# A change to a kernel

A Trainium2 kernel in Tile. Each change is traced through the code before it is run; then its result is given, and at the end why.

## The inputs

From the reference program:

~~~python
D_MODEL = 1024
BATCH = 1
SEQ = 512
DEPTH = 1
DEC_BATCH = 1
DEC_SEQ = 256
PAST_LEN = 128
N_META = 16
N_ATT_HEADS = 8
ATT_DH = 64
ATT_DV = 2 * ATT_DH
ATT_QK = N_ATT_HEADS * 2 * ATT_DH
ATT_V = N_ATT_HEADS * ATT_DV
Q_BLOCK = 128
NUM_BUCKETS = 32
MAX_DISTANCE = 128
SSM_HEADS = 16
SSM_HEADDIM = 64
SSM_INNER = SSM_HEADS * SSM_HEADDIM
SSM_GROUPS = 2
SSM_STATE = 64
SSM_CONV = 7
SSM_CONV_DIM = SSM_INNER + 2 * SSM_GROUPS * SSM_STATE
CHUNK = 128
D_MIX = ATT_V + SSM_INNER
D_IN_PROJ = 2 * ATT_QK + ATT_V + SSM_INNER + SSM_CONV_DIM + 2 * SSM_HEADS
D_FF = 2816
EPS = 1e-6
kernel_name = "hymba_diffattn_ssd_macaron_encoder"
_first_inputs = setup_inputs
_narrow_inputs = setup_inputs
~~~

The reference program's inputs, by name, type and shape:

~~~text
x_prompt: float32 [1, 512, 1024]
x_sample: float32 [1, 256, 1024]
meta_tokens: float32 [16, 1024]
ffn1_norm_w: float32 [1, 1024]
ffn1_w_gate: float32 [1, 1024, 2816]
ffn1_w_up: float32 [1, 1024, 2816]
ffn1_w_down: float32 [1, 2816, 1024]
mix_norm_w: float32 [1, 1024]
w_in: float32 [1, 1024, 5408]
rel_bias: float32 [32, 8]
lambda_q1: float32 [1, 64]
lambda_k1: float32 [1, 64]
lambda_q2: float32 [1, 64]
lambda_k2: float32 [1, 64]
attn_subln_w: float32 [1, 128]
conv_w: float32 [1, 7, 1280]
conv_b: float32 [1, 1280]
dt_bias_fwd: float32 [1, 16]
dt_bias_bwd: float32 [1, 16]
a_log_fwd: float32 [1, 16]
a_log_bwd: float32 [1, 16]
ssm_d: float32 [1, 16]
ssm_norm_w: float32 [1, 1024]
w_out: float32 [1, 2048, 1024]
ffn2_norm_w: float32 [1, 1024]
ffn2_w_gate: float32 [1, 1024, 2816]
ffn2_w_up: float32 [1, 1024, 2816]
ffn2_w_down: float32 [1, 2816, 1024]
final_norm_w: float32 [1024]
~~~

## The kernel

This version passes the check below. Parts that the changes do not touch are left out, as marked.

~~~python
import math
from contextlib import ExitStack, contextmanager
import concourse.bass as bass
import concourse.tile as tile
from concourse import mybir
from concourse.masks import make_identity
F32 = mybir.dt.float32
F32R = mybir.dt.float32r
AF = mybir.ActivationFunctionType
ALU = mybir.AluOpType
PSUM = bass.MemoryType.PSUM
P = 128
D = 1024
KD = D // P
NMETA = 16
NPR = 512
NSA = 256
T1 = NMETA + NPR + NSA
T2 = NPR + NSA
# ... lines 20 to 23 left out
NH = 8
NSH = 16
SO = NMETA + NPR + 3
XW = SO + NMETA + NSA
# ... lines 28 to 35 left out
TBW = 912
# ... lines 37 to 42 left out
def body(tc, x_prompt, x_sample, meta_tokens, ffn1_norm_w, ffn1_w_gate, ffn1_w_up, ffn1_w_down,
# ... lines 44 to 47 left out
    V = nc.vector
    S = nc.scalar
    G = nc.gpsimd
    top = ExitStack()
    const = top.enter_context(tc.tile_pool(name="const", bufs=1))
    wp = top.enter_context(tc.tile_pool(name="wp", bufs=1))
    sm = top.enter_context(tc.tile_pool(name="sm", bufs=1))
    wk = top.enter_context(tc.tile_pool(name="wk", bufs=1))
    pp = top.enter_context(tc.tile_pool(name="pp", bufs=1, space=PSUM))
    dram = top.enter_context(tc.tile_pool(name="dram", bufs=1, space=bass.MemoryType.DRAM))
    def w3(n=XW + 1, dt=F32):
        return wk.tile([P, XW + 1], dt, tag="w3", name="w3", bufs=31)[:, :n]
    def row_u():
        return w3(T1, F32R)
    stretch = []
    def next_stretch(name):
        if stretch:
            stretch.pop().close()
        st = ExitStack()
        pool = st.enter_context(tc.tile_pool(name=name, bufs=1, reuse_waits="tile"))
# ... lines 68 to 78 stand in the diff
        return pp.tile([P, 512], F32, tag="mm", name="ps_mm", bufs=2)
    def ps_x():
        return pp.tile([P, 512], F32, tag="x", name="ps_x", bufs=2)
    def ps_s():
        return pp.tile([P, 2, 512], F32, tag="S", name="ps_s", bufs=2)
    turn = [0]
    def ps_any():
        turn[0] ^= 1
        return ps_mm() if turn[0] else ps_x()
    ident = const.tile([P, P], F32, name="ident")
    make_identity(nc, ident)
    ones = const.tile([P, P], F32, name="ones")
    V.memset(ones, 1.0)
    start = const.tile([P, 1], F32, name="start")
    S.activation(start, ones[:, 0:1], AF.Silu)
    HALF1 = [(0, T1 // 2), (T1 // 2, T1 // 2)]
# ... lines 95 to 101 stand in the diff
        jobs.append((key, "1", (len(raws_in),)))
        raws_in.append((src, k0, nk, c0, ncol))
    def plan_w8(key, src, c0, ncol=256):
        for k0 in (0, 4):
            plan_1((key, k0), src, k0, 4, c0, ncol)
    def plan_fast(key, src, c0):
        a = len(raws_in)
# ... lines 109 to 130 stand in the diff
    w_in0, w_out0 = w_in[0], w_out[0]
    plan_w8("x8", w_in0, 5120)
    W_IN_AT = {"x": 4096, "q": 0, "z": 3072}
    MIX_ORDER = [("x", 0), "dt"] + [("x", i) for i in (1, 2, 3)] + [(key, i) for key in "zq" for i in range(4)]
    for key in MIX_ORDER:
        if key == "dt":
            plan_w8("dt", w_in0, 5376, 32)
        else:
            plan_w8(key, w_in0, W_IN_AT[key[0]] + 256 * key[1])
    for pr in range(4):
        for key, at in (("v", 2048), ("k", 1024)) if pr == 0 else (("k", 1024), ("v", 2048)):
            plan_w8((key, pr), w_in0, at + 256 * pr)
    OUT_K = (8, 12, 0, 4)
# ... lines 144 to 150 stand in the diff
    @contextmanager
    def behind(ins):
        with ExitStack() as st:
            for i in ins:
                st.enter_context(tc.issue_after(i.ins))
            yield
    NRAW, NHL = 2, 4
    last_use = {r: j for j, (_, _, rs) in enumerate(jobs) for r in rs}
    class Weights:
        raw, ready = {}, {}
        n_dma = n_split = n_got = n_free = n_used = 0
        def dma(self):
            if self.n_dma >= len(raws_in):
                return
            src, k0, nk, c0, ncol = raws_in[self.n_dma]
            if self.n_dma in (2, 3):
                t = w4(D).rearrange("p (k f) -> p k f", k=4)
            else:
                t = wp.tile([P, 4, 256], F32, tag="wr", name="wr", bufs=NRAW)
# ... lines 170 to 175 left out
        def split(self):
            j = self.n_split
            key, kind, rs = jobs[j]
            while self.n_dma <= max(rs):
                self.dma()
            raw = [self.raw[r] for r in rs]
            hi = wp.tile([P, 4, 256], F32R, tag="wh", name="wh", bufs=NHL)
            lo = wp.tile([P, 4, 256], F32R, tag="wl", name="wl", bufs=NHL)
            if kind == "1":
                _, _, nk, _, ncol = raws_in[rs[0]]
                ins = split(hi[:, :nk, :ncol], lo[:, :nk, :ncol], raw[0][:, :nk, :ncol])
                if ncol == 32:
                    V.tensor_copy(hi[:, :nk, 32:64], lo[:, :nk, :32].bitcast(F32))
                self.ready[key] = [(hi[:, i, :], lo[:, i, :]) for i in range(nk)]
            else:
                ins = self.split_fast(key, kind, raw, hi, lo)
            for r in rs:
                if last_use[r] == j:
                    del self.raw[r]
                    self.n_used += 1
            self.n_split += 1
            while self.n_dma < max(self.n_used, 2) + NRAW and self.n_dma < len(raws_in):
                self.dma()
            return ins
        def split_fast(self, key, kind, raw, hi, lo):
            x, y = slice(0, P), slice(P, 2 * P)
            if kind == "c":
                ins = split(hi, lo, raw[0])
                self.ready[key] = [[(hi[:, i, c], lo[:, i, c]) for i in range(4)] for c in (x, y)]
                return ins
            hv, lv = (t.rearrange("p a b -> p (a b)").rearrange("p (s k f) -> p s k f", s=2, k=4) for t in (hi, lo))
# ... lines 207 to 221 stand in the diff
        def pump(self, most=1):
            while most and self.n_split < min(len(jobs), self.n_free + NHL):
                self.split()
                most -= 1
        def get(self, key):
            assert jobs[self.n_got][0] == key, (jobs[self.n_got][0], key)
            while self.n_split <= self.n_got:
                assert self.n_split < self.n_free + NHL
                self.split()
            self.n_got += 1
            return self.ready.pop(key)
        def get8(self, key):
            return self.get((key, 0)) + self.get((key, 4))
        def free(self, n):
            self.n_free += n
    W = Weights()
    agenda = []
    def later(gen):
        agenda.append(gen)
    def done(free=0):
        W.free(free)
        W.pump()
        for g in list(agenda):
            if next(g, None) is None:
                agenda.remove(g)
    def complete(gen):
        if gen in agenda:
            agenda.remove(gen)
            for _ in gen:
                pass
# ... lines 252 to 255 left out
    def mm3(ps, a, b, start, stop, onto=False):
        (ah, al), (bh, bl) = a, b
        nc.tensor.matmul(ps, ah, bh, start=start, stop=False, skip_group_check=onto)
        nc.tensor.matmul(ps, al, bh, start=False, stop=False, skip_group_check=onto)
        last_mm[0] = nc.tensor.matmul(ps, ah, bl, start=False, stop=stop, skip_group_check=onto)
    def cut(pair, a, b):
        return [x[:, a:b] for x in pair]
    def dense(ps, ws, m, xs, o, n, k0=0, k1=None):
        k = len(ws)
        for i in range(k0, k if k1 is None else k1):
            mm3(ps, cut(ws[i], m * P, (m + 1) * P), cut(xs[i], o, o + n), i == 0, i == k - 1)
    def rsqrt(v, name):
        shape = list(v.shape)
        r = small(shape, name + "r", 2)
        t = small(shape, name + "t")
        V.tensor_scalar(t.bitcast(I32), v.bitcast(I32), 1, None, ALU.logical_shift_right)
        V.tensor_scalar(r.bitcast(I32), t.bitcast(I32), -1.0, float(MAGIC), ALU.mult, ALU.add)
        for _ in range(3):
            V.tensor_tensor(t, r, v, ALU.mult)
            V.scalar_tensor_tensor(t, t, -0.5, r, ALU.mult, ALU.mult)
            V.scalar_tensor_tensor(r, t, 1.5, r, ALU.add, ALU.mult)
        return r
    def diags(r, tiles):
        dg = w3()
        for i, (j, n) in enumerate(tiles):
            V.tensor_scalar(dg[:n, i * P:i * P + n], ident[:n, :n], r[:n, j:j + 1], None, ALU.mult)
        return dg
    def bcast(dst, dg, tiles):
        ps = ps_x()
        c = 0
        for i, (_, n) in enumerate(tiles):
            nc.tensor.matmul(ps[:, c:c + n], ones[:n, :], dg[:n, i * P:i * P + n], start=True, stop=True)
            c += n
        S.copy(dst[:, :c], ps[:, :c])
    def add_sq(h, m, sums, new=w3):
        if m == 0:
            sums.append(new(h.shape[-1]))
            S.activation(sums[0], h, AF.Square)
        elif m < KD - 1:
            sq = new(h.shape[-1])
            S.activation(sq, h, AF.Square)
            G.tensor_tensor(sums[0], sums[0], sq, ALU.add)
        else:
            sums.append(new(h.shape[-1]))
            V.tensor_tensor(sums[1], h, h, ALU.mult)
    def tok_rstd(sums, n, tn, name):
        nt = n // tn
        ps = ps_x()
# ... lines 304 to 318 left out
    class Norm:
        def __init__(self, h, w, halves, tn, name):
            self.__dict__.update(h=h, w=w, halves=halves, tn=tn, name=name)
            self.u = None
            self.ss = {}
            self.chains = {}
        def after(self, m, hf):
            o, n = self.halves[hf]
            add_sq(self.h[m][:, o:o + n], m, self.ss.setdefault(hf, []))
            if m == KD - 1:
                self.chains[hf] = self.chain(o, n, self.ss[hf])
                later(self.chains[hf])
        def get(self, hf):
            for i in (range(2) if hf is None else (hf,)):
                complete(self.chains[i])
            return self.u
        def chain(self, o, n, ss):
            yield 1
            if self.u is None:
                self.u = new_u()
            tiles = [(j, self.tn) for j in range(n // self.tn)]
            r = tok_rstd(ss, n, self.tn, self.name)
            dg = diags(r, tiles)
            yield 1
            r_bc = w3(n)
            bcast(r_bc, dg, tiles)
            for k in range(0, KD, 2):
# ... lines 346 to 424 stand in the diff
            if not hf:
                self.B = [[], []]
                self.rb = w3(2 * n)
                self.T = {}
            u = self.B[hf]
            pairs = []
            tiles = [(j, self.tn) for j in range(n // self.tn)]
            r = tok_rstd(ss, n, self.tn, self.name)
            dg = diags(r, tiles)
            yield 1
            r_bc = self.rb[:, o:o + n]
            bcast(r_bc, dg, tiles)
            def two(t):
                return t[:, :n], t[:, n:2 * n]
            def normed(dst, k, c):
                V.scalar_tensor_tensor(dst, self.h[k][:, c:c + n], self.w[:, k:k + 1], self.rb[:, c:c + n],
                                       ALU.mult, ALU.mult)
            def halves_of(hi, lo, t):
                S.copy(hi, t)
                V.tensor_tensor(lo, t, hi.bitcast(F32), ALU.subtract)
            for k in range(KD):
                hi, lo = two(row_u())
# ... lines 447 to 455 left out
                halves_of(hi, lo, t)
                u.append((hi, lo))
# ... lines 458 to 465 left out
            for k in range(4):
                (t11, t12), (t21, t22) = (two(x) for x in pairs[k])
                V.tensor_tensor(t12, t11, t12, ALU.subtract)
                V.tensor_tensor(t22, t22, t12, ALU.add)
                V.tensor_tensor(t11, t11, t22, ALU.subtract)
                V.tensor_tensor(t21, t21, t22, ALU.subtract)
                for i, (key, t) in enumerate((("t2", t22), ("n1", t12), ("m3", t11), ("m4", t21))):
                    pair = two(f3(2 * n, F32R))
                    halves_of(*pair, t)
                    self.T.setdefault(key, []).append(pair)
# ... lines 476 to 508 stand in the diff
            B, T = norm.B, norm.T
            def prod(ps, n, ws, us, go_on=False):
                for i in range(4):
                    mm3(ps[:, :n], ws[i], cut(us[i], 0, n), i == 0 and not go_on, i == 3, go_on)
            def out(m, hf):
# ... lines 514 to 520 stand in the diff
                    split_g(m, o, n)
            def wget(kind):
                st[kind] = W.get(((f, "gu"[which], pr), kind))
            at = {}
            def p1():
# ... lines 526 to 536 stand in the diff
                prod(st["x"], n0, st["a"][0], B[0][:4])
                S.copy(at[m0, 0], st["x"][:, :n0])
                done(1)
            def p6():
                wget("b")
                prod(st["y"], n0, st["b"][0], T["t2"])
                V.tensor_tensor(at[m1, 0], at[m0, 0], st["y"][:, :n0], ALU.subtract)
                done()
            def p5():
                st["z"] = ps_mm()
                prod(st["z"], n1, st["b"][1], T["n1"])
                V.tensor_tensor(at[m1, 1], st["z"][:, :n1], at[m1, 0][:, :n1], ALU.add)
                done(1)
            def p2():
# ... lines 551 to 557 stand in the diff
                    split_g(m0, o0, n0)
                done()
# ... lines 560 to 571 stand in the diff
            def p4():
                prod(st["q"], n0, st["c"][1], T["m4"], True)
                V.tensor_tensor(at[m1, 0], st["q"][:, :n0], at[m1, 0], ALU.subtract)
                out(m1, 0)
                done(1)
            return [p1, p6, p5, p2, p7, p3, p4]
        def d_unit(ws, k0, m, part):
            o, n = part
            ps = ps_any()
            dense(ps[:, :n], ws, m % 2, [g_t[k0 + i] for i in range(len(ws))], o, n)
# ... lines 582 to 589 stand in the diff
                        for m in (2 * cp, 2 * cp + 1):
                            d_unit(ws, k0, m, halves[i])
# ... lines 592 to 611 stand in the diff
                    if late:
                        late()
                    for step in steps[1:6]:
# ... lines 615 to 622 stand in the diff
    fr_d = dram.tile([NH, P, NREL], F32, name="fr_d")
    h1 = [w3(T1) for _ in range(KD)]
    toks = [(meta_tokens, NMETA, 0)]
    toks += [(x_prompt[0, i * P:(i + 1) * P, :], P, NMETA + i * P) for i in range(NPR // P)]
    toks += [(x_sample[0, i * P:(i + 1) * P, :], P, NMETA + NPR + i * P) for i in range(NSA // P)]
    prm1 = small([8, P], "prm1")
    S.dma_start(out=prm1, in_=ffn1_norm_w[0].rearrange("(k p) -> k p", p=P))
    xt = []
    def load_x(i):
        src, n, c = toks[i]
        t = w4(D)
        nc.sync.dma_start(out=t[:n], in_=src)
        xt.append(t)
    for i in range(3):
        load_x(i)
    for i in (3, 5):
        W.dma()
        W.dma()
        load_x(i)
        load_x(i + 1)
    n1w = const.tile([P, 8], F32, name="n1w")
    u1 = new_u()
    rms1 = w3(T1)
    PARTS = [(0, NMETA + 2 * P), (NMETA + 2 * P, 2 * P), (NMETA + 4 * P, 2 * P)]
    def put(j, c, n):
        hi, lo = cut(u1[j], c, c + n)
        src = h1[j][:, c:c + n]
        a = S.activation(hi, src, AF.Copy, scale=n1w[:, j:j + 1])
        return a, V.scalar_tensor_tensor(lo, src, n1w[:, j:j + 1], hi.bitcast(F32), ALU.mult, ALU.subtract)
    def put_h(eng, j, ps, c, n):
        if eng:
            return S.copy(h1[j][:, c:c + n], ps)
        return V.tensor_copy(h1[j][:, c:c + n], ps)
    def flip(ps, j, i):
        n = toks[i][1]
        nc.tensor.transpose(ps, xt[i][:n, j * P:(j + 1) * P], ident[:n, :n])
    def squares(tiles):
        ss = small([P, 4], "xss", 2)[:, :len(tiles)]
        V.memset(ss, 1.0)
        junk = w4(D)
        for a, i in enumerate(tiles):
            n = toks[i][1]
            ins = S.activation(junk[:n], xt[i][:n], AF.Square, accum_out=ss[:n, a:a + 1])
            yield ss, ins
    def first_norm(tiles, ss):
        n = len(tiles)
        v = small([P, 4], "xv", 2)[:, :n]
        V.tensor_scalar(v, ss, 1.0 / D, EPS, ALU.mult, ALU.add)
        at = [(a, toks[i][1]) for a, i in enumerate(tiles)]
        dg = diags(rsqrt(v, "xr"), at)
        yield 1
        bcast(rms1[:, toks[tiles[0]][2]:], dg, at)
        yield 1
    def take_x(b, ins):
        i0 = 2 * b + 1
        c = toks[i0][2]
        with behind(ins + [last_mm[0]]):
            pss = [ps_s().rearrange("p b (j t) -> p (b j) t", j=2) for _ in range(2)]
            for j in range(8):
# ... lines 682 to 691 left out
        with behind(ins):
            for ss, _ in squares([i0, i0 + 1]):
# ... lines 694 to 697 left out
    ps = ps_s()[:, 0, :]
# ... lines 699 to 704 left out
    for js in ((0, 1, 2), (3, 4, 5), (6, 7)):
        ps = (ps_x if js[0] == 3 else ps_mm)()
        at = [ps[:, C0 * i:C0 * i + C0] for i in range(len(js))]
# ... lines 708 to 715 left out
    with behind([a]):
        _, a = next(sq)
    with behind([a]):
        a, _ = W.split()
    ins = [a, ins]
    for js in (range(4), range(4, 8)):
        ps = ps_x() if js[0] else ps_s()[:, 0, :]
# ... lines 723 to 735 left out
    with behind(ins):
        next(chain)
        W.split()
        after_x = list(W.split())
    prm = small([P, P], "B", 4)
# ... lines 741 to 743 left out
    for src, n in rows:
        offs.append(o)
# ... lines 746 to 748 left out
    prmT = const.tile([P, P], F32, name="prmT")
    mixw, n2w, finw, ssmw, cbw = (prmT[:, a:a + n] for a, (_, n) in zip(offs, rows))
    subw = const.tile([P, 1], F32, name="subw")
    dvec = const.tile([P, 8], F32, name="dvec")
    dtb = const.tile([P, 32], F32, name="dtb")
# ... lines 754 to 759 stand in the diff
        for _ in range(30):
            yield 1
        V.memset(prm, 0.0)
        for (src, n), a in zip(rows, offs):
# ... lines 764 to 770 stand in the diff
        rep(dtb[:, 0:16], dt_bias_fwd[0], P)
# ... lines 772 to 780 stand in the diff
        nc.tensor.transpose(ps[:, :P], prm, ident)
# ... lines 782 to 790 stand in the diff
            V.tensor_copy(fv[:, lo + RLO:hi + RLO + 1], rbT[:, b:b + 1].to_broadcast([NH, hi - lo + 1]))
        yield 1
        nc.sync.dma_start(out=fv_d, in_=fv)
        yield 1
        for hd in range(NH):
            nc.sync.dma_start(out=fr_d[hd], in_=fv_d[hd].partition_broadcast(P))
            yield 1
# ... lines 798 to 811 stand in the diff
    q_d = dram.tile([NH, P, T2], F32, name="q_d")
    yg_d = dram.tile([KD, P, T2], F32, name="yg_d")
    att_d = dram.tile([NH, P, T2], F32, name="att_d")
    ar_d = dram.tile([2, NSH, T2], F32, name="ar_d")
    CH = [NMETA + P * c if c < 4 else SO + NMETA + P * (c - 4) for c in range(6)]
    tris = w3()
# ... lines 818 to 828 left out
    dt2 = w4(T1)
    sel = const.tile([64, 32], F32, name="sel")
# ... lines 831 to 847 left out
    def x_unit(ws, t, hf, free):
# ... lines 849 to 855 left out
        ps = ps_any()
# ... lines 857 to 860 left out
        else:
            S.copy(pad[:, 3 + HT:3 + HT + E0], ps[:, :E0])
            S.copy(pad[:, SO + 3 + NMETA:SO + 3 + NMETA + NSA], ps[:, E0:HT])
        done(free)
    def conv(t):
        pad = pads.pop(t)
        acc = w4(XW)
        S.activation(acc, pad[:, 0:XW], AF.Identity, bias=cbw[:, t:t + 1], scale=prmT[:, cw0 + t:cw0 + t + 1])
        for j in range(1, 7):
            cw = cw0 + 10 * j + t
            V.scalar_tensor_tensor(acc, pad[:, j:j + XW], prmT[:, cw:cw + 1], acc, ALU.mult, ALU.add)
            if j % 3 == 0:
                yield 1
        xbc[t] = w4(XW + 1) if t >= 8 else w3()
        S.activation(xbc[t][:, :XW], acc, AF.Silu)
    w8 = W.get8("x8"), W.get8(("x", 0))
    for hf in range(2):
        for i, t in enumerate((8, 9, 0, 1)):
            x_unit(w8[i // 2], t, hf, 2 * hf * (i % 2))
# ... lines 880 to 885 stand in the diff
        V.tensor_scalar(nega, nega, -1.0, None, ALU.mult)
        S.activation(lam2, lam2, AF.Exp)
        V.tensor_tensor(neglam, lam2[:, 1:2], lam2[:, 0:1], ALU.subtract)
        V.tensor_scalar(neglam, neglam, -LAM_INIT, None, ALU.add)
    def ssm_prep():
        rows3 = [w3() for _ in range(3)]
        def part(i, a, c):
            return rows3[i][:, a:a + 32 * c].rearrange("p (c h) -> p c h", h=32)
        dt, a, b = part(0, 0, 7), part(0, 224, 7), part(0, 448, 7)
        c_, lnd, asp = part(1, 0, 7), part(1, 224, 7), part(1, 448, 6)
        dec, cd = part(2, 0, 7), part(2, 224, 6)
        ps = ps_x()
# ... lines 898 to 933 left out
        ps = ps_x()
# ... lines 935 to 951 left out
    def tok_X(col, n):
        X = w4(D)
        ps = ps_s()
# ... lines 955 to 958 left out
    def tok_B(col, n):
        B = small([P, P], "B", 4)
        ps = ps_x()
# ... lines 962 to 970 left out
        ps = ps_s()
# ... lines 972 to 976 left out
    def seq(chunks, meta_col):
# ... lines 978 to 981 left out
        X, B = tok_X(meta_col, NMETA), tok_B(meta_col, NMETA)
        yield 1
        ps = states([(decayed(X, NMETA, 6, 0), B, NMETA)])
# ... lines 985 to 1018 left out
        for i, c in enumerate(chunks):
            col = CH[c]
            kk = 128 if i < L - 1 else 64
            X = Xs[c]
# ... lines 1023 to 1078 left out
        ws = W.get8(("v", pr))
# ... lines 1080 to 1114 left out
    def gated():
        r2_bc = w4(T2)
        for q, (a, o, n) in enumerate(SEQ):
            r = tok_rstd([ssm["ss", q]], n, P, "n2")
            yield 1
            tiles = [(j, P) for j in range(n // P)]
# ... lines 1121 to 1141 left out
    for key in MIX_ORDER[2:]:
        kind, pr = key
        ws = W.get8(key)
        for m in range(2):
# ... lines 1146 to 1153 left out
            for hf, (o, n) in enumerate(REAL):
                ps = ps_mm()
                dense(ps[:, :n], ws, m, um(), o, n)
                dst = r[:, o - NMETA:o - NMETA + n]
# ... lines 1158 to 1161 left out
    for _ in v_units(0):
# ... lines 1163 to 1165 left out
    NS = NMETA + NPR
    def k_units(pr):
        ws = W.get8(("k", pr))
        for m in range(2):
            kh = [w3(NK, F32R) for _ in range(2)]
            kt[2 * pr + m] = kh
            for hf, (o, n) in enumerate(HALF1):
# ... lines 1173 to 1176 left out
                for step in range(2):
                    for c in range(2):
                        a, b = slice(64 * c, 64 * c + 64), slice(64 - 64 * c, 128 - 64 * c)
                        for s0, s1, d0 in ((0, n, 0),) if hf == 0 else ((0, NS - o, o), (NS - o, n, NS + NMETA)):
                            dst = kh[c][:, d0:d0 + s1 - s0]
# ... lines 1182 to 1191 left out
    nf = FastNorm([None] * KD, n2w, HALF2, P, "nf")
# ... lines 1193 to 1199 left out
    def prep_y(k):
        load_y(k)
        load_y(k + 1)
        pair = xo[8 + k] = [row_u()[:, :T2] for _ in range(2)]
        split(*pair, raws.pop(k))
    def prep_att(hd):
        if hd in att_sb:
            raw = att_sb.pop(hd)
        else:
            raw = w4(T2)
            nc.sync.dma_start(out=raw, in_=att_d[hd])
        pair = xo[hd] = [row_u()[:, :T2] for _ in range(2)]
        ps = ps_s()
        for q in range(6):
            nc.tensor.transpose(ps[:, q // 3, (q % 3) * P:(q % 3 + 1) * P], raw[:, q * P:(q + 1) * P], ident)
        hi, lo = (x.rearrange("p (b t) -> p b t", b=2) for x in pair)
        S.activation(hi, ps[:, :, :384], AF.Copy, scale=subw[:, 0:1])
        V.scalar_tensor_tensor(lo, ps[:, :, :384], subw[:, 0:1], hi.bitcast(F32), ALU.mult, ALU.subtract)
    def o_unit(ws, part, m, hf, free):
# ... lines 1219 to 1222 left out
        ps = ps_mm() if part < 3 else ps_any()
        k0 = OUT_K[part]
        dense(ps[:, :n], ws, m % 2, [xo[k0 + k] for k in range(4)], o, n)
        dst = h2[m][:, o:o + n]
# ... lines 1227 to 1231 left out
        for cp in range(KD // 2):
# ... lines 1233 to 1245 left out
        for pr in range(1, 4):
# ... lines 1247 to 1250 left out
        for part in range(3):
            yield from out_units(part)
    filler = fill()
    def unit(n=1):
        for _ in range(n):
            next(filler, None)
    def scores(tb, qh, kh, i, c):
        nk = NS if i < 4 else NMETA + NSA
        nb, w = (2, nk // 2) if i < 4 else (1, nk)
        k0 = 0 if i < 4 else NS
        ps = ps_s()
# ... lines 1262 to 1266 left out
    def softmax_a(tb, qh, kh, i, A, s0s):
# ... lines 1268 to 1276 left out
        dst = A[i]
        pss = [scores(tb, qh, kh, i, c) for c in range(2)]
        for c in range(2):
            e = es[c]
            V.tensor_tensor_reduce(
                out=e[:, :nk].rearrange("p (b w) -> p b w", b=nb), in0=pss[c][:, :nb, :w],
                in1=tb[:, x0:x0 + nk].rearrange("p (b w) -> p b w", b=nb),
                scale=-1.0, scalar=3.0e38, op0=ALU.add, op1=ALU.min, accum_out=nmx[:, c:c + 1])
# ... lines 1285 to 1292 left out
    def load_q(hd):
        tb = tb_t[hd] = w4(TBW)
        src = fr_d[hd]
# ... lines 1296 to 1298 left out
        for c in range(2):
            lo = w3(T2, F32R)
            for d in range(2):
                nc.sync.dma_start(out=lo[64 * d:64 * d + 64].bitcast(F32), in_=q_d[hd, 64 * c:64 * c + 64, :])
            hi = w3(T2, F32R)
# ... lines 1304 to 1306 left out
        ps = ps_s()
# ... lines 1308 to 1331 left out
    for _ in range(8):
        unit()
        steps("k")
    for _ in side:
# ... lines 1336 to 1338 left out
    for hd in range(NH):
        pr, hm = divmod(hd, 2)
        A = []
# ... lines 1342 to 1358 left out
        for (q0, nq, tiles) in ((0, 4, [(c, n, j) for j, (c, n) in enumerate(KTILES[:5])]),
                                (4, 2, [(0, NMETA, 0), (NMETA, P, 5), (NMETA + P, P, 6)])):
# ... lines 1361 to 1381 left out
    for _ in filler:
# ... lines 1383 to 1385 left out
    ws = {}
    for hf in range(2):
# ... lines 1388 to 1391 left out
    h2l = [h2[m] for m in range(KD)]
    ssf = {}
    LAST = [(0, NPR), (NPR, NSA)]
    def final(m, hf):
# ... lines 1396 to 1398 left out
        S.activation(hs, hs, AF.Identity, scale=finw[:, m:m + 1])
        if m == KD - 1:
            later(finish(hf))
    def finish(hf):
        o, n = LAST[hf]
        for _ in range(1 if hf else 3):
            yield 1
        r = tok_rstd(ssf[hf], n, P, "no")
        for q in range(n // P):
            j = o // P + q
            ob = w4(D)
# ... lines 1410 to 1414 left out
            for k in range(KD):
                nc.tensor.transpose(pss[k // 4][:, k % 4 * P:k % 4 * P + P], h2l[k][:, j * P:(j + 1) * P], ident)
            if hf:
                V.tensor_scalar(ob[:, 512:], pss[1], r[:, q:q + 1], None, ALU.mult)
                S.activation(ob[:, :512], pss[0], AF.Copy, scale=r[:, q:q + 1])
            elif q % 2:
                V.tensor_scalar(ob.rearrange("p (b f) -> p b f", b=2), both_b, r[:, q:q + 1], None, ALU.mult)
            else:
                S.activation(ob.rearrange("p (b f) -> p b f", b=2), both_b, AF.Copy, scale=r[:, q:q + 1])
# ... lines 1424 to 1430 stand in the diff
_INS = ['x_prompt', 'x_sample', 'meta_tokens', 'ffn1_norm_w', 'ffn1_w_gate', 'ffn1_w_up', 'ffn1_w_down',
        'mix_norm_w', 'w_in', 'rel_bias', 'lambda_q1', 'lambda_k1', 'lambda_q2', 'lambda_k2', 'attn_subln_w',
        'conv_w', 'conv_b', 'dt_bias_fwd', 'dt_bias_bwd', 'a_log_fwd', 'a_log_bwd', 'ssm_d', 'ssm_norm_w',
        'w_out', 'ffn2_norm_w', 'ffn2_w_gate', 'ffn2_w_up', 'ffn2_w_down', 'final_norm_w']
_OUTS = [((1, 512, 1024), 'float32'), ((1, 256, 1024), 'float32')]
def kernel(**inputs):
# ... lines 1437 to 1441 left out
    for name in _INS:
        a = _np.ascontiguousarray(inputs[name])
        arrays[f"in_{name}_dram"] = a
        args.append(nc.dram_tensor(f"in_{name}_dram", a.shape, mybir.dt.from_np(a.dtype), kind="ExternalInput").ap())
    for i, (shape, dtype) in enumerate(_OUTS):
        dt = mybir.dt.from_np(_np.dtype(dtype))
        args.append(nc.dram_tensor(f"out_{i}_dram", shape, dt, kind="ExternalOutput").ap())
# ... lines 1449 to 1452 left out
~~~

## The check

Each version is built for the chip and then run in the instruction-level simulator with its race detector on. The run must end, and the outputs must be finite and agree with the reference within bounds. A version can fail by a data race, a semaphore race, a deadlock, NaN or inf, wrong values, a read of memory that it has not written, or a refusal by the build. The simulator fills memory that was never written with NaN and refuses most reads of bytes that still belong to an earlier tile. Tile gives a tile its slot at its first write; tiles of one tag take their slots in the order in which the code first writes them, while other ready work may be reordered; a deadlock over slots is found when the kernel is built.

## Change 1, to the kernel above

~~~diff
--- before.py
+++ after.py
@@ -68,11 +68,17 @@
         stretch.append(st)
         stretch_pool[0] = pool
     stretch_pool = [None]
-    next_stretch("mix")
+    next_stretch("tokens")
     def w4(n=1056, dt=F32):
         return stretch_pool[0].tile([P, 1056], dt, tag="w4", name="w4", bufs=15)[:, :n]
     def f3(n, dt=F32):
         return stretch_pool[0].tile([P, XW + 1], dt, tag="f3", name="f3", bufs=18)[:, :n]
+    def f1_sum():
+        return stretch_pool[0].tile([P, T1], F32R, tag="f1s", name="f1s", bufs=12)
+    def f1_row():
+        return stretch_pool[0].tile([P, T1], F32R, tag="f1g", name="f1g", bufs=5)
+    def f1(n):
+        return stretch_pool[0].tile([P, T1], F32, tag="f1t", name="f1t", bufs=2)[:, :n]
     def small(shape, name, bufs=1):
         return sm.tile(shape, F32, tag=name, name=name, bufs=bufs)
     def ps_mm():
@@ -95,7 +101,7 @@
     HALF2 = [(0, T2 // 2), (T2 // 2, T2 // 2)]
     REAL = [(NMETA + o, n) for o, n in HALF2]
     NPAIR = KF // 2
-    BOUNDS = [0, 1, 3, 5, 7, 9, NPAIR]
+    GROUPS = {1: [0, 2, 3, 5, 7, 9, NPAIR], 2: [0, 1, 3, 5, 7, 9, NPAIR]}
     raws_in = []
     jobs = []
     def plan_1(key, src, k0, nk, c0, ncol):
@@ -109,22 +115,15 @@
         for kind, r in (("a", (a,)), ("b", (a, a + 1)), ("c", (a + 1,)), ("d", (a, a + 1))):
             jobs.append(((key, kind), kind, r))
         raws_in.extend((src, k0, 4, c0, 256) for k0 in (0, 4))
-    def plan_ffn_fast(f, wg, wu, wd):
-        for g in range(len(BOUNDS) - 1):
-            for pr in range(BOUNDS[g], BOUNDS[g + 1]):
+    def plan_ffn(f, wg, wu, wd):
+        bounds = GROUPS[f]
+        for g in range(len(bounds) - 1):
+            for pr in range(bounds[g], bounds[g + 1]):
                 for key, src in (("g", wg), ("u", wu)):
-                    (plan_fast if pr else plan_w8)((f, key, pr), src, pr * 256)
+                    (plan_fast if g else plan_w8)((f, key, pr), src, pr * 256)
             plan_down(f, wd, g)
-    def plan_ffn(f, wg, wu, wd):
-        for g in range(len(BOUNDS) - 1):
-            for i, pr in enumerate(range(BOUNDS[g], BOUNDS[g + 1])):
-                plan_w8((f, "g", pr), wg, pr * 256)
-                plan_w8((f, "u", pr), wu, pr * 256)
-                if i == 0 and g > 0:
-                    plan_down(f, wd, g - 1)
-        plan_down(f, wd, len(BOUNDS) - 2)
     def plan_down(f, wd, g):
-        k0, k1 = 2 * BOUNDS[g], 2 * BOUNDS[g + 1]
+        k0, k1 = 2 * GROUPS[f][g], 2 * GROUPS[f][g + 1]
         for cp in range(KD // 2):
             plan_1((f, "d", g, cp), wd, k0, k1 - k0, cp * 256, 256)
     plan_ffn(1, ffn1_w_gate[0], ffn1_w_up[0], ffn1_w_down[0])
@@ -144,7 +143,7 @@
     for part, k0 in enumerate(OUT_K):
         for cp in range(4):
             plan_1(("o", part, cp), w_out0, k0, 4, 256 * cp, 256)
-    plan_ffn_fast(2, ffn2_w_gate[0], ffn2_w_up[0], ffn2_w_down[0])
+    plan_ffn(2, ffn2_w_gate[0], ffn2_w_up[0], ffn2_w_down[0])
     def split(hi, lo, src):
         a = S.copy(hi, src)
         return a, V.tensor_tensor(lo, src, hi.bitcast(F32), ALU.subtract)
@@ -207,15 +206,15 @@
             if kind == "a":
                 ins = split(hv[:, 0], lv[:, 0], raw[0][:, :, x])
             else:
-                sums = stretch_pool[0].tile([P, 2 * 4 * P], F32, tag="sums", name="sums", bufs=1)
-                t = sums.rearrange("p (s k f) -> p s k f", s=2, k=4)
                 if kind == "b":
+                    sums = stretch_pool[0].tile([P, 2 * 4 * P], F32, tag="sums", name="sums", bufs=1)
+                    t = self.sums = sums.rearrange("p (s k f) -> p s k f", s=2, k=4)
                     V.tensor_tensor(t[:, 1], raw[0][:, :, y], raw[1][:, :, y], ALU.add)
                     V.tensor_tensor(t[:, 0], t[:, 1], raw[0][:, :, x], ALU.add)
                 else:
-                    V.tensor_tensor(t[:, 0], raw[0][:, :, x], raw[0][:, :, y], ALU.add)
-                    V.tensor_tensor(t[:, 1], raw[1][:, :, x], raw[1][:, :, y], ALU.add)
-                    V.tensor_tensor(t[:, 1], t[:, 0], t[:, 1], ALU.add)
+                    t, self.sums = self.sums, None
+                    V.tensor_tensor(t[:, 1], raw[0][:, :, x], raw[0][:, :, y], ALU.add)
+                    V.tensor_tensor(t[:, 0], t[:, 0], raw[1][:, :, x], ALU.add)
                 ins = split(hv, lv, t)
             self.ready[key] = [[(hv[:, q, i], lv[:, q, i]) for i in range(4)] for q in range(1 if kind == "a" else 2)]
             return ins
@@ -346,79 +345,12 @@
                 make_u(self.h, self.w, r_bc, o, o + n, self.u, (k, k + 1))
                 if k < KD - 2:
                     yield 1
-    def ffn(f, h, halves, u, after, first=None, last=None, rms=None):
-        g_t = {}
-        def gate_up(pr):
-            sg = {}
-            w = {}
-            parts = (first or halves) if pr == 0 else halves
-            end = len(parts) - 1
-            def unit(which, m, i):
-                o, n = parts[i]
-                if which not in w:
-                    w[which] = W.get8((f, "gu"[which], pr))
-                ps = ps_any()
-                dense(ps[:, :n], w[which], m, u(i if pr == 0 else None), o, n)
-                if which == 0:
-                    if i == 0:
-                        sg[m] = w3()
-                    t = sg[m][:, o:o + n]
-                    if rms is None:
-                        S.activation(t, ps[:, :n], AF.Silu)
-                    else:
-                        V.tensor_tensor(t, ps[:, :n], rms[:, o:o + n], ALU.mult)
-                        S.activation(t, t, AF.Silu)
-                        V.tensor_tensor(t, t, rms[:, o:o + n], ALU.mult)
-                else:
-                    if i == 0:
-                        g_t[2 * pr + m] = [w4(T1, F32R), w4(T1, F32R)]
-                    t = sg[m][:, o:o + n]
-                    V.tensor_tensor(t, ps[:, :n], t, ALU.mult)
-                    split(*cut(g_t[2 * pr + m], o, o + n), t)
-                done(2 if i == end and m else 0)
-            if pr == 0:
-                for i in range(len(parts)):
-                    for which in range(2):
-                        for m in range(2):
-                            unit(which, m, i)
-            else:
-                for which in range(2):
-                    for m in range(2):
-                        for i in range(len(parts)):
-                            unit(which, m, i)
-        def d_unit(ws, k0, m, part):
-            o, n = part
-            ps = ps_any()
-            dense(ps[:, :n], ws, m % 2, [g_t[k0 + i] for i in range(len(ws))], o, n)
-            dst = h[m][:, o:o + n]
-            V.scalar_tensor_tensor(dst, ps[:, :n], 0.5, dst, ALU.mult, ALU.add)
-        def down(g):
-            k0 = 2 * BOUNDS[g]
-            if g < len(BOUNDS) - 2:
-                for cp in range(KD // 2):
-                    ws = W.get((f, "d", g, cp))
-                    for m in (2 * cp, 2 * cp + 1):
-                        for i, part in enumerate(halves):
-                            d_unit(ws, k0, m, part)
-                            done(1 if m % 2 and i else 0)
-            else:
-                ws = {}
-                parts = last or halves
-                for i, part in enumerate(parts):
-                    for m in range(KD):
-                        if m % 2 == 0 and i == 0:
-                            ws[m // 2] = W.get((f, "d", g, m // 2))
-                        d_unit(ws[m // 2], k0, m, part)
-                        after(m, i)
-                        done(1 if m % 2 and i == len(parts) - 1 else 0)
-        ng = len(BOUNDS) - 1
-        for g in range(ng):
-            for i, pr in enumerate(range(BOUNDS[g], BOUNDS[g + 1])):
-                gate_up(pr)
-                if i == 0 and g > 0:
-                    down(g - 1)
-        down(ng - 1)
     class FastNorm(Norm):
+        def ready(self):
+            self.get(None)
+            self.B[1][:4] = [None] * 4
+        def over(self):
+            self.B = self.T = None
         def chain(self, o, n, ss):
             hf = int(o > 0)
             yield 1
@@ -476,33 +408,54 @@
                     if i == 1:
                         yield 1
                 yield 1
-    def ffn_fast(f, h, halves, norm, after, last):
+    def ffn(f, h, halves, norm, after, last, new_g, new_up, first, parts=None, rms=None, ended=None):
+        bounds = GROUPS[f]
         g_t = {}
         (o0, n0), (o1, n1) = halves
         sg = {}
         def split_g(m, o, n):
             if m not in g_t:
-                g_t[m] = [w3(T2, F32R), w3(T2, F32R)]
+                g_t[m] = [new_g(), new_g()]
             split(*cut(g_t[m], o, o + n), sg[m][:, o:o + n])
-        def first():
+        def act(t, src, o, n):
+            if rms is None:
+                S.activation(t, src, AF.Silu)
+            else:
+                V.tensor_tensor(t, src, rms[:, o:o + n], ALU.mult)
+                S.activation(t, t, AF.Silu)
+                V.tensor_tensor(t, t, rms[:, o:o + n], ALU.mult)
+        def plain(pr):
             ws = {}
-            for i, (o, n) in enumerate(halves):
+            pieces = (parts if pr == 0 else None) or halves
+            end = len(pieces) - 1
+            def unit(which, m, i):
+                o, n = pieces[i]
+                if which not in ws:
+                    ws[which] = W.get8((f, "gu"[which], pr))
+                ps = ps_any()
+                xs, c = first(i if pr == 0 else None, i)
+                dense(ps[:, :n], ws[which], m, xs, c, n)
+                if not i and not which:
+                    sg[2 * pr + m] = w3(h[0].shape[-1])
+                t = sg[2 * pr + m][:, o:o + n]
+                if which == 0:
+                    act(t, ps[:, :n], o, n)
+                else:
+                    V.tensor_tensor(t, ps[:, :n], t, ALU.mult)
+                    split_g(2 * pr + m, o, n)
+                done(2 if i == end and m else 0)
+            if pr == 0:
+                for i in range(len(pieces)):
+                    for which in range(2):
+                        for m in range(2):
+                            unit(which, m, i)
+            else:
                 for which in range(2):
-                    if not i:
-                        ws[which] = W.get8((f, "gu"[which], 0))
                     for m in range(2):
-                        ps = ps_any()
-                        norm.get(i)
-                        dense(ps[:, :n], ws[which], m, norm.B[i], 0, n)
-                        if not i and not which:
-                            sg[m] = w3(T2)
-                        t = sg[m][:, o:o + n]
-                        if which == 0:
-                            S.activation(t, ps[:, :n], AF.Silu)
-                        else:
-                            V.tensor_tensor(t, ps[:, :n], t, ALU.mult)
-                            split_g(m, o, n)
-                        done(2 if i and m else 0)
+                        for i in range(len(pieces)):
+                            unit(which, m, i)
+            for m in range(2):
+                del sg[2 * pr + m]
         def quad(which, pr):
             m0, m1 = 2 * pr, 2 * pr + 1
             st = {}
@@ -514,7 +467,7 @@
                 o, n = halves[hf]
                 t = at[m, hf]
                 if which == 0:
-                    S.activation(t, t, AF.Silu)
+                    act(t, t, o, n)
                 else:
                     s = sg[m][:, o:o + n]
                     V.tensor_tensor(s, s, t, ALU.mult)
@@ -526,11 +479,11 @@
                 wget("a")
                 if which == 0:
                     for m in (m0, m1):
-                        sg[m] = w3(T2)
+                        sg[m] = w3(h[0].shape[-1])
                         for hf, (o, n) in enumerate(halves):
                             at[m, hf] = sg[m][:, o:o + n]
                 else:
-                    ta, tb = f3(n0 + max(n0, n1)), f3(n1)
+                    ta, tb = new_up(2 * n0), new_up(n1)
                     at[m0, 0], at[m0, 1], at[m1, 0], at[m1, 1] = ta[:, :n0], ta[:, :n1], ta[:, n0:2 * n0], tb
                 S2 = ps_s()
                 st["x"], st["y"] = S2[:, 0], S2[:, 1]
@@ -551,7 +504,7 @@
                 wget("c")
                 prod(st["x"], n0, st["c"][0], B[0][4:], True)
                 if which == 0:
-                    S.activation(at[m0, 0], st["x"][:, :n0], AF.Silu)
+                    act(at[m0, 0], st["x"][:, :n0], o0, n0)
                 else:
                     s = sg[m0][:, o0:o0 + n0]
                     V.tensor_tensor(s, st["x"][:, :n0], s, ALU.mult)
@@ -560,12 +513,12 @@
             def p7():
                 wget("d")
                 st["q"] = ps_x()
-                prod(st["q"], n0, st["d"][0], T["m3"])
+                prod(st["q"], n0, st["d"][1], T["m3"])
                 V.tensor_tensor(at[m1, 1], st["q"][:, :n1], at[m1, 1], ALU.subtract)
                 out(m1, 1)
                 done()
             def p3():
-                prod(st["z"], n1, st["d"][1], B[1][4:], True)
+                prod(st["z"], n1, st["d"][0], B[1][4:], True)
                 V.tensor_tensor(at[m0, 1], st["z"][:, :n1], at[m1, 0][:, :n1], ALU.add)
                 out(m0, 1)
                 done(1)
@@ -582,8 +535,8 @@
             dst = h[m][:, o:o + n]
             V.scalar_tensor_tensor(dst, ps[:, :n], 0.5, dst, ALU.mult, ALU.add)
         def down(g):
-            k0 = 2 * BOUNDS[g]
-            if g < len(BOUNDS) - 2:
+            k0 = 2 * bounds[g]
+            if g < len(bounds) - 2:
                 for cp in range(KD // 2):
                     ws = W.get((f, "d", g, cp))
                     for i in (1, 0) if g else (0, 1):
@@ -592,20 +545,22 @@
                             done(1 if m % 2 and i == (0 if g else 1) else 0)
             else:
                 ws = {}
-                for i, part in enumerate(last):
+                pieces = last or halves
+                for i, part in enumerate(pieces):
                     for m in range(KD):
                         if m % 2 == 0 and i == 0:
                             ws[m // 2] = W.get((f, "d", g, m // 2))
                         d_unit(ws[m // 2], k0, m, part)
                         after(m, i)
-                        done(1 if m % 2 and i == len(last) - 1 else 0)
-        first()
-        norm.get(None)
+                        done(1 if m % 2 and i == len(pieces) - 1 else 0)
+            g_t.clear()
+        for pr in range(bounds[0], bounds[1]):
+            plain(pr)
+        norm.ready()
         down(0)
-        norm.B[1][:4] = [None] * 4
-        for g in range(1, len(BOUNDS) - 1):
+        for g in range(1, len(bounds) - 1):
             late = None
-            for pr in range(BOUNDS[g], BOUNDS[g + 1]):
+            for pr in range(bounds[g], bounds[g + 1]):
                 for which in range(2):
                     steps = quad(which, pr)
                     steps[0]()
@@ -615,8 +570,10 @@
                         step()
                     late = steps[6]
             late()
-            if g == len(BOUNDS) - 2:
-                next_stretch("end")
+            if g == len(bounds) - 2:
+                norm.over()
+                if ended:
+                    ended()
             down(g)
     h_d = dram.tile([KD, P, T2], F32, name="h_d")
     fv_d = dram.tile([NH, NREL], F32, name="fv_d")
@@ -754,6 +711,7 @@
     nega = const.tile([P, 32], F32, name="nega")
     lam2 = const.tile([P, 2], F32, name="lam2")
     neglam = const.tile([P, 1], F32, name="neglam")
+    rbT = const.tile([NH, 32], F32, name="rbT")
     def parameters():
         def rep(dst, src, n):
             nc.sync.dma_start(out=dst, in_=src.partition_broadcast(n))
@@ -764,7 +722,6 @@
             nc.sync.dma_start(out=prm[a:a + n, :], in_=src.rearrange("(k p) -> k p", p=P))
         nc.sync.dma_start(out=prm[cw0:cw0 + 70, :], in_=conv_w[0].rearrange("t (k p) -> (t k) p", p=P))
         nc.sync.dma_start(out=prm[sub0:sub0 + 1, :], in_=attn_subln_w[0:1])
-        rbT = small([NH, 32], "rbT")
         nc.sync.dma_start(out=rbT, in_=rel_bias.rearrange("b h -> h b"))
         for j in range(2):
             rep(dvec[64 * j:64 * j + 64, :], ssm_d[0].rearrange("(m j) -> j m", j=2)[j], 64)
@@ -772,9 +729,9 @@
         rep(dtb[:, 16:32], dt_bias_bwd[0], P)
         rep(nega[:, 0:16], a_log_fwd[0], P)
         rep(nega[:, 16:32], a_log_bwd[0], P)
-        lqk = w4(256).rearrange("p (i d) -> p i d", i=4)
+        lqk = [small([P, P], "B", 4).rearrange("p (i d) -> p i d", i=2) for _ in range(2)]
         for i, src in enumerate((lambda_q1, lambda_k1, lambda_q2, lambda_k2)):
-            rep(lqk[:, i, :], src[0], P)
+            rep(lqk[i // 2][:, i % 2, :], src[0], P)
         for _ in range(4):
             yield 1
         ps = ps_x()
@@ -782,9 +739,10 @@
         V.tensor_copy(prmT, ps[:, :P])
         V.tensor_scalar(subw, prmT[:, sub0:sub0 + 1], 1.0 - LAM_INIT, None, ALU.mult)
         for i in range(2):
-            V.tensor_tensor(lqk[:, 2 * i, :], lqk[:, 2 * i, :], lqk[:, 2 * i + 1, :], ALU.mult)
-            V.reduce_sum(lam2[:, i:i + 1], lqk[:, 2 * i, :], mybir.AxisListType.X)
+            V.tensor_tensor(lqk[i][:, 0, :], lqk[i][:, 0, :], lqk[i][:, 1, :], ALU.mult)
+            V.reduce_sum(lam2[:, i:i + 1], lqk[i][:, 0, :], mybir.AxisListType.X)
         yield 1
+    def distances():
         fv = w4()[:NH, :NREL]
         V.memset(fv[:, NREL - 1:NREL], 0.0)
         for lo, hi, b in RUNS:
@@ -798,14 +756,77 @@
     takes = [None, take_x(1, after_x), take_x(2, after_x)]
     later(takes[1])
     later(parameters())
-    def u_first(i):
+    class Blocks:
+        (o0, n), (o1, _) = HALF1
+        T = {}
+        def __init__(self):
+            self.B = [[cut(x, o, o + self.n) for x in u1] for o, _ in HALF1]
+            self.made = self.sums()
+        def part(self, k, hf):
+            o = HALF1[hf][0]
+            return h1[k][:, o:o + self.n], n1w[:, k:k + 1]
+        def split(self, key, t, pair=None):
+            if pair is None:
+                tile_ = f1_sum()
+                pair = tile_[:, :self.n], tile_[:, self.n:]
+            hi, lo = pair
+            S.copy(hi, t)
+            V.tensor_tensor(lo, t, hi.bitcast(F32), ALU.subtract)
+            self.T.setdefault(key, []).append(pair)
+        def first_sum(self, k):
+            a = f1(2 * self.n)
+            b12, n1 = a[:, :self.n], a[:, self.n:]
+            x, w = self.part(k, 1)
+            S.activation(b12, x, AF.Copy, scale=w)
+            x, w = self.part(k, 0)
+            V.scalar_tensor_tensor(n1, x, w, b12, ALU.mult, ALU.subtract)
+            return b12, n1
+        def sums(self):
+            for k in range(4):
+                m4, n1 = self.first_sum(k)
+                b = f1(2 * self.n)
+                t2, m3 = b[:, :self.n], b[:, self.n:]
+                x, w = self.part(k + 4, 1)
+                V.scalar_tensor_tensor(t2, x, w, n1, ALU.mult, ALU.add)
+                x, w = self.part(k, 0)
+                V.scalar_tensor_tensor(m3, x, w, t2, ALU.mult, ALU.subtract)
+                yield 1
+                x, w = self.part(k + 4, 0)
+                V.scalar_tensor_tensor(m4, x, w, t2, ALU.mult, ALU.subtract)
+                self.split("t2", t2)
+                yield 1
+                self.split("m3", m3)
+                self.split("m4", m4)
+                yield 1
+        def ready(self):
+            complete(self.made)
+            for k in range(4):
+                self.split("n1", self.first_sum(k)[1], self.B[1][k])
+        def over(self):
+            self.B = self.T = None
+            u1.clear()
+    blocks = Blocks()
+    def u_first(i, _):
         if i:
             complete(takes[i])
             if i == 1:
                 later(takes[2])
-        return u1
+            elif blocks.made not in agenda and not blocks.T:
+                xt.clear()
+                next_stretch("ffn1")
+                later(blocks.made)
+        return u1, PARTS[i][0] if i is not None else HALF1[_][0]
+    rows_g = [0]
+    def g_first():
+        i = rows_g[0]
+        rows_g[0] += 1
+        if i < 4:
+            return row_u()
+        i -= 8
+        return row_u() if i >= 0 and (i - 4) % 8 < 3 and i >= 4 or 0 <= i < 3 else f1_row()
     nm = Norm(h1, mixw, HALF1, 98, "nm")
-    ffn(1, h1, HALF1, u_first, nm.after, first=PARTS, rms=rms1)
+    ffn(1, h1, HALF1, blocks, nm.after, None, g_first, f1, u_first, PARTS, rms1)
+    next_stretch("mix")
     def um(hf=None):
         return nm.get(hf)
     z_d = dram.tile([KD, P, T2], F32, name="z_d")
@@ -880,6 +901,7 @@
     dt_unit(W.get8("dt"))
     for k in range(KD):
         nc.sync.dma_start(out=h_d[k], in_=h1[k][:, NMETA:T1])
+    later(distances())
     ssm = {}
     def exps():
         S.activation(nega, nega, AF.Exp)
@@ -1424,7 +1446,10 @@
             dst = y_prompt[0, j * P:(j + 1) * P, :] if j < 4 else y_sample[0, (j - 4) * P:(j - 3) * P, :]
             nc.sync.dma_start(out=dst, in_=ob)
             yield 1
-    ffn_fast(2, h2l, HALF2, nf, final, LAST)
+    def u_second(i, hf):
+        nf.get(hf if i is None else i)
+        return nf.B[hf], 0
+    ffn(2, h2l, HALF2, nf, final, LAST, lambda: w3(T2, F32R), f3, u_second, ended=lambda: next_stretch("end"))
     drain()
     stretch.pop().close()
     top.close()
~~~

### Trace

1. The diff in order.
 - Stretch "mix" becomes "tokens". New tags f1s (12), f1g (5) and f1t (2) hold rows of 784 fp32.
 - `BOUNDS` becomes `GROUPS`, and group 0 of layer 1 now holds pairs 0 and 1. Both layers use the a/b/c/d job plan.
 - `split_fast` keeps `sums` from job "b" to job "d", and the order of the two sums in "d" swaps.
 - The old `ffn` goes. `ffn_fast` becomes `ffn`, with `plain`, `act`, `new_g`, `new_up`, `first` and `ended`.
 - p7 and p3 swap `st["d"]` indices. `g_t.clear()` and `norm.over()` are added.
 - `rbT` moves to const, `lqk` moves to two "B" tiles, and `distances()` is split off and queued later.
 - `Blocks`, `g_first`, stretches "ffn1" and "mix", and `u_second` are new, and `u_first` is rewritten.

2. Weight algebra. Write W11 and W12 for raw[0] columns x and y, and W21 and W22 for raw[1]. Job "b" leaves t1 = W12+W22 and t0 = t1+W11. Job "d" writes t1 = W11+W12, then t0 = t0+W21, the sum of all four. So d[0] is the full sum and d[1] is W11+W12. p7 now reads `st["d"][1]` and p3 reads `st["d"][0]`, which matches the old roles.

3. Does `self.sums` survive from b to d? The four jobs are planned contiguously, so no other "b" comes between. Could a stretch change fall between them? "ffn1" opens in pair 0, and at least pair 1's plain jobs and down(0)'s four jobs still precede the first fast job. Look-ahead is `self.n_free + NHL`, four jobs. "mix" follows the last down, and "end" opens after the last quad. No pair b/d straddles any of them.

4. Input sums. Old: t12 = U11−U12, t22 = U22+t12, t11 = U11−t22, t21 = U21−t22. New: `first_sum` gives n1 = U11−U12, then t2 = U22+n1, m3 = U11−t2, m4 = U21−t2, the last written over b12 after b12's last read. The signs agree. `ready` writes n1 into `self.B[1][k]`, the U12 halves for k<4. Later quads read B[0][:4], B[0][4:], B[1][4:] and T, so U12 has no later reader. The f1s count is 4 × 3 = 12 tiles, equal to its bufs.

5. Scaling. u1 carries only the norm weight, and `act` multiplies by rms before and after Silu. The second product covers the up projection. The sums are linear and rms is per token column, so scaling after recombination in `out` is right: at[m,hf] is scaled with its own columns.

6. Parameters. `lqk` halves are [P,2,64] views of [P,128] tiles. Rows 0 and 1 are both loaded before the product, and lam2's two columns are written before `exps`. The "B" tag has 4 slots: prm plus two is three. `rbT` keeps its 128 bytes per partition, in const. `distances` takes about a dozen steps, and `x_unit` ends with `done(free)` across several units before attention, so fr_d is queued well ahead of `load_q`.

7. Space of "ffn1": 12×3136 + 5×3136 + 2×3136 + 4096 = 63,680 bytes. The w4 tag of "mix" takes 15×4224 = 63,360. The new stretch is 320 bytes larger, so the peak rises by that much there.

8. Slots of w3, with `bufs=31`. Old layer-1 products went to `[w4(T1, F32R), w4(T1, F32R)]`. Now `g_first` returns `row_u()` for calls 0 to 3, and `row_u` is `w3(T1, F32R)`. Count what is live in pair 0:
 - `h1 = [w3(T1) for _ in range(KD)]`: 8.
 - `u1 = new_u()`: hi and lo for each of 8 k. The body of `new_u` is left out. `put` cuts u1[j] into hi and lo over all T1 columns, and the one row allocator named for it is `row_u`, so 16 is the natural count.
 - `rms1 = w3(T1)`: 1.
 - `sg[2 * pr + m] = w3(h[0].shape[-1])` for m = 0, 1: 2.
 - `g_t[0]`, `g_t[1]`: 4.
 The total is 31, every slot.

9. Is any other w3 tile needed while these are live? `first_norm` calls `diags`, which begins with `dg = w3()`, and `bcast` then fills rms1 from it. Run pair 0 by hand. In part 0, units (0,0) and (0,1) write sg[0] and sg[1]; units (1,0) and (1,1) write the four g rows. Then `u_first(1, ...)` runs `complete(takes[1])` and only then `later(takes[2])`. A generator body does not start before its first `next`, so the dg of tokens 5 and 6 is written after all four g rows in program order. Only how early takes[1] makes its own dg depends on lines left out.

10. Could one of the 31 be released before that dg? sg[0] is written and read in part 2 at `rms[:, o:o + n]`, which needs the rms1 columns that this dg produces. The g rows get their part 2 columns in the same units and are read in `down(0)`. u1 is read by part 2, and h1 by `sums`. rms1 is read to the end of the layer. None frees first: dg waits for a slot, and each slot waits for part 2, which waits for dg. The old code held 8+16+1+2 = 27 here, so its dg had room.

11. Does the slot rule leave a way out? Tiles of one tag are first written in code order, so dg cannot overtake the g rows that hold the last slots. The loop is closed, and the build looks for exactly this.

12. Later groups: from call 8 on, three w3 rows per group plus two sg make 30 with the 25 fixed, and five f1g rows complete a two-pair group's eight. In the next quad's p1 only sg[m0] is written before `late()`, so that stage has room.

13. Forecast. The algebra, the stretch moves and the parameter moves hold. The tight place is w3 in pair 0: 31 tiles live, and the 32nd, takes[2]'s dg, is required before any can end. That points to a slot deadlock found at the build. The reservation is the unseen body of `new_u` and the unseen tail of `take_x`.

Verdict before the run: it deadlocks (chance of passing: 27 in 100).

### Result

The version deadlocked.

~~~text
DeadlockException: Deadlock detected!
Tile wr_698 (needed by I-699, InstDMACopy from kernel.py::169) is waiting for a slot of tag 'wr' (without tag= or offset=, a tile's tag is its name) of pool 'wp' (bufs=2); all of that tag's slots are held by wr_243, wr_249.
Tile wh_694 (needed by I-696, InstTensorCopy from kernel.py::148) is waiting for a slot of tag 'wh' (without tag= or offset=, a tile's tag is its name) of pool 'wp' (bufs=4); all of that tag's slots are held by wh_173, wh_222, wh_239, wh_245.
Tile w3_440 (needed by I-441, InstTensorScalarPtr from kernel.py::280) is waiting for a slot of tag 'w3' (without tag= or offset=, a tile's tag is its name) of pool 'wk' (bufs=31); all of that tag's slots are held by w3_120, w3_121, w3_122, w3_123, w3_124, w3_125, w3_126, w3_127, w3_128, w3_129, w3_130, w3_131, w3_132, w3_133, w3_134, w3_135, w3_136, w3_285, w3_340, w3_378, w3_379, w3_416, w3_417, w3_87, w3_88, w3_89, w3_90, w3_91, w3_92, w3_93, w3_94.
Tile ps_mm_628 (needed by I-633, InstMatmult from kernel.py::257) is waiting for a slot of tag 'mm' of pool 'pp' (bufs=2); all of that tag's slots are held by ps_mm_447, ps_mm_545.
Tile f1t_1090 (needed by I-1091, InstActivation from kernel.py::780) is waiting for a slot of tag 'f1t' (without tag= or offset=, a tile's tag is its name) of pool 'ffn1' (bufs=2); all of that tag's slots are held by f1t_1080, f1t_1085.
If the tiles on a line above must be live at the same time, raise bufs= for their tag or give some of them another tag.
  line 1474, in kernel: with tile.TileContext(nc) as tc:
~~~

## Trying a fix

Steps 8 to 11 found it: w3_440, wanted by I-441 in `diags`, is the 32nd w3 tile against bufs=31, and the 31 listed holders are all live. The wr, wh, mm and f1t lines likely wait downstream. `first_norm`'s `dg` needs another tag; "tokens" already offers w4.

~~~diff
--- before.py
+++ after.py
@@ -275,6 +275,6 @@
             V.scalar_tensor_tensor(r, t, 1.5, r, ALU.add, ALU.mult)
         return r
-    def diags(r, tiles):
-        dg = w3()
+    def diags(r, tiles, new=w3):
+        dg = new()
         for i, (j, n) in enumerate(tiles):
             V.tensor_scalar(dg[:n, i * P:i * P + n], ident[:n, :n], r[:n, j:j + 1], None, ALU.mult)
@@ -627,5 +627,5 @@
         V.tensor_scalar(v, ss, 1.0 / D, EPS, ALU.mult, ALU.add)
         at = [(a, toks[i][1]) for a, i in enumerate(tiles)]
-        dg = diags(rsqrt(v, "xr"), at)
+        dg = diags(rsqrt(v, "xr"), at, w4)
         yield 1
         bcast(rms1[:, toks[tiles[0]][2]:], dg, at)
~~~

Pair 0 then fits its 31 w3 slots. Printed w4 writers in "tokens" are seven `xt` tiles, two raws, likely three junk tiles and three `dg`: 15, the tag's count, and `takes[2]` completes before "ffn1" opens. No space is added. The main risk is a second w3 shortage at the end of layer 1, where three product rows now overlap the new norm rows; a count gives about 30. A pass is more likely than not. Chance of passing: 74 in 100.

The patched version passed the check.

The pass confirms that the `dg` of `first_norm` was the w3 tile too many and that w4 has room for it; the patched version was not run on a chip. It cures the fault and adds no dependency edge by hand, keeping all of the change. The `dg` now shares w4's 15 slots. The three junk tiles, and the wr, wh, mm and f1t lines as downstream waits, rested partly on left-out lines. The pass names no w3 peak at the layer's end.

## Why change 1 failed

The rule is the check's: a slot is given at first write, and tiles of one tag are first written in code order, so a tile that the holders' own completion depends on needs a slot that none of them holds. The kernel before the change kept its g rows in `w4(T1, F32R)`, which left w3 at 27 and room for `dg`.

On a chip. The build stops while the instructions are being ordered, so no program exists and nothing reaches a chip.

The trace in hindsight. Steps 8 to 11 decided it, and the count of 31 and the old 27 recount correctly. The size of `u1`, taken as 16 in step 8 from an unseen body, is borne out by the holder list.

One detail is likely wrong. Steps 9 and 13 name takes[2]'s dg, that of tokens 5 and 6. Tiles and instructions appear to share one id sequence, and only 22 ids lie between w3_417 and w3_440. A part 1 unit issues 8 × 3 = 24 matmuls, and `later(takes[2])` comes inside the first such unit, whose matmuls precede its `done`. The dg is then that of `takes[1]`, tokens 3 and 4; step 10's "part 2" becomes part 1, and the same loop closes. Step 9 did leave the timing of `takes[1]` open.

No second fault showed once this one was mended.

To carry over. When a change moves long-lived rows into a shared tag, count the tag's live tiles at the tightest point, including short-lived tiles that interleaved generators take from it and on which the holders' own completion depends.
